# A change to a kernel

A Trainium2 kernel in raw Bass. Each change is traced through the code before it is run; then its result is given, and at the end why.

## The inputs

From the reference program:

~~~python
D_MODEL = 1024
BATCH = 1
SEQ = 256
DEPTH = 1
MLA_HEADS = 8
MLA_Q_RANK = 384
MLA_KV_RANK = 256
MLA_NOPE_DIM = 128
MLA_ROPE_DIM = 64
MLA_V_DIM = D_MODEL // MLA_HEADS
ROPE_THETA = 10000.0
Q_BLOCK = 128
DIL_GROUPS = ((128, 1), (512, 4), (2048, 16))
DIL_HEADS = 8
DIL_HEAD_DIM = D_MODEL // DIL_HEADS
N_DIL_HEADS = len(DIL_GROUPS) * DIL_HEADS
REL_BUCKETS = 32
REL_MAX_DIST = 1024
N_EXPERTS = 16
EC_CAPACITY_FACTOR = 2
D_FF_EXPERT = 2 * D_MODEL
N_BRANCHES = 2
NORM_EPS = 1e-6
NEG_INF = -1e30
COLS_DIL = len(DIL_GROUPS) * 3 * DIL_HEADS * DIL_HEAD_DIM
SPLIT_SIZES = (MLA_Q_RANK, MLA_KV_RANK, MLA_ROPE_DIM, COLS_DIL, N_BRANCHES * D_MODEL)
D_IN = sum(SPLIT_SIZES)
DEPTH_2 = 2
N_MIXERS = 2
N_SSD_LAYERS = (DEPTH_2 + N_MIXERS - 1) // N_MIXERS
N_LRU_LAYERS = DEPTH_2 // N_MIXERS
SSD_EXPAND = 2
SSD_D_INNER = SSD_EXPAND * D_MODEL
SSD_HEADDIM = 64
SSD_HEADS = SSD_D_INNER // SSD_HEADDIM
SSD_GROUPS = 4
SSD_HPG = SSD_HEADS // SSD_GROUPS
SSD_D_STATE = 128
def setup_inputs(seed=0):
    out = dict(first_inputs(seed))
    for name, value in second_inputs(seed + 1).items():
        if name != "x":
            out[name + "_2"] = value
    return out
def setup_inputs(seed=0):
    import zlib
    import numpy as np
    out = dict(_drawn_inputs(seed))
    spreads = {}
    factors = {'g_norm_mix': 6.433,
     'g_q_lat': 8.0,
     'g_kv_lat': 8.0,
     'g_norm_ffn': 3.61,
     'ssd_conv_b_2': 3.615,
     'lru_b_in_2': 2.698,
     'lru_conv_b_2': 2.911,
     'lru_b_gx_2': 26.328,
     'lru_b_ga_2': 46.653,
     'lru_b_out_2': 3.82,
     'ffn_conv_b_2': 4.27}
    for name, (base, spread) in spreads.items():
        noise = np.random.default_rng([zlib.crc32(name.encode()), seed]).standard_normal(out[name].shape)
        drawn = base * np.exp(spread * noise) if base else spread * noise
        out[name] = __import__('jax').numpy.asarray(drawn.astype(out[name].dtype))
    for name, factor in factors.items():
        out[name] = (out[name] * factor).astype(out[name].dtype)
    return out
~~~

## The kernel

This version passes the check below. Parts that the changes do not touch are left out, as marked.

~~~python
from contextlib import ExitStack
import concourse.bass as bass
from concourse import mybir
F32 = mybir.dt.float32
BF16 = mybir.dt.bfloat16
I32 = mybir.dt.int32
ALU = mybir.AluOpType
ACT = mybir.ActivationFunctionType
AX = mybir.AxisListType
P = 128
T = 256
TC = T // P
D = 1024
KD = D // P
# ... lines 15 to 24 left out
DIL_SCALE = 128.0 ** -0.5
# ... lines 26 to 34 left out
SSD_IN, SSD_H, SSD_G = 2048, 32, 4
NZ, NX = 16, 24
# ... lines 37 to 51 left out
def column_map():
    at, pieces, tile = {}, [], 0
# ... lines 54 to 66 left out
    return at, pieces, tile
COL, PIECES, N_TILES = column_map()
EARLY = len(ROW_TILES[0])
CONST = {"ident": (0, 128), "tri": (128, 128), "ones": (256, 128), "after": (384, 128),
         "rot": (512, 128), "iota": (640, 256), "freq": (896, 1), "eps": (897, 1), "token": (898, 1),
         "same_expert": (899, 16), "bucket_row": (915, 1)}
N_CONST = 916
RING_A, RING_MOE, RING_TAIL = 4, 9, 6
SLOT = 4096
MOE_SLOT = (4, 5, 1, 2, 6, 7, 8, 3, 0)
# ... lines 77 to 83 stand in the diff
    out = ["ada"] * 4 + ["mla_in"] * 2 + ["gates", "uq", "uq", "ukv"] + ["gates"] * 3
    for j in range(18):
        out.append("dil")
        if ada_after(j) is not None:
# ... lines 88 to 93 left out
class Stream:
    def __init__(self):
        self.pos, self.slots, self.need, self.frees, self.incs, self.first = {}, {}, {}, {}, {}, {}
# ... lines 97 to 134 left out
ST = Stream()
# ... lines 136 to 146 left out
def proj_done(sems, used, t):
    name, j, _, is_last = A_TILES[t]
    if is_last:
        return used, ST.pos[name][j] + 1
    return sems["pj_ps"], sum(not x[3] for x in A_TILES[:t + 1])
TILES = {"ssd_z": [4] * 4, "ssd_x": [4] * 6, "lru_in": [4] * 5, "lru_g": [NL]}
def tile_done(sems, used, sem, phases, t):
    plain = 0
    for name in phases:
        for j, n in enumerate(TILES[name]):
            if t < n:
                if t == n - 1:
                    return used, ST.first[name] + j + 1
                return sems[sem], plain + t + 1
            t -= n
            plain += n - 1
# ... lines 163 to 169 stand in the diff
             ("ssd2", 4, 512), ("ssd3", 4, 512), ("mix_post0", 8, D), ("ffn_pre0", 8, D),
             ("ffn_post0", 8, D), ("mix_pre1", 8, D), ("mix_post1", 8, D), ("ffn_pre1", 8, D),
             ("ffn_post1", 8, D)]
    out, done = {}, 0
# ... lines 174 to 178 left out
NORM = norm_list()
SEMS = ["x_loaded", "pos_loaded", "bias_in", "const_loaded", "early_loaded", "small_loaded", "router_in",
        "rows_t", "cols_ready", "x_t", "x_ready", "cond_ready", "ada_row", "ada_col", "mod_ready",
        "pos_chain", "rope_ready", "pos_done", "bias_hot", "bias_dve", "bias_fold", "near_ready", "far_t", "far_bt", "far_ps", "far_hot", "far_out", "far_ready", "sq_ready", "ss_ps",
        "std_ready", "rstd_ready", "h_ready", "h1_act", "h1_dve", "pj_ps", "pj_ev", "rot_ps", "rope_tmp", "rope_out",
        "s_ps", "s_read", "max_chain", "nmx_ready", "p_exp", "rden_ready", "p_norm", "pt_ps", "pt_ev",
        "o_ps", "o_ev", "o_read", "g_ready", "oa_gated", "mix_tmp", "mix_ready", "x1_ps", "x_new", "h2_part",
        "wr_zero", "lgt_ps", "lgt_ev", "lg_ps", "rt_chain", "nrmx_ready", "lg_exp", "aff_ready", "aft_ps",
        "h2t_ps", "h2t_ready", "diag_ready", "selb_ps", "sel_ready", "gi_in", "gi_ps", "gi_ready",
# ... lines 188 to 194 stand in the diff
        "zb_ready"]
def program(nc, A, out):
    with ExitStack() as ctx:
        def sb(name, n, dt=F32):
            return ctx.enter_context(nc.sbuf_tensor(name, [P, n], dt))
        s = {n: ctx.enter_context(nc.semaphore(n)) for n in SEMS}
        slot_in = [ctx.enter_context(nc.semaphore(f"slot_in{i}")) for i in range(RING_MOE)]
        used = ctx.enter_context(nc.semaphore("used"))
# ... lines 203 to 205 left out
        xT_ = sb("xT", KD * T)
        hT_ = sb("hT", KD * T)
        so_ = sb("so", 2 * KD * T)
# ... lines 209 to 211 left out
        zb = sb("zb", P, BF16)
        PS = ctx.enter_context(nc.psum_tensor("PS", [P, 8, 512], F32))
# ... lines 214 to 216 left out
        ident, ones, tri, after, rot = (cst(n) for n in ("ident", "ones", "tri", "after", "rot"))
        tri_ones = const[:, 128:384]
        iota, freq, eps, token, same_expert, bucket_row = (
            cst(n) for n in ("iota", "freq", "eps", "token", "same_expert", "bucket_row"))
        sq_, oa_ = so_[:, 0:KD * T], so_[:, KD * T:2 * KD * T]
        xT, hT, sq, oaT = (t.rearrange("p (k t) -> p k t", t=T) for t in (xT_[:, :], hT_[:, :], sq_, oa_))
        mixT = sq
        def slot(i, k, n, base=0):
            return arena[:, i * SLOT + base:i * SLOT + base + k * n].rearrange("p (k n) -> p k n", n=n)
        def view(tile, at, k, n):
            return tile[:, at:at + k * n].rearrange("p (k n) -> p k n", n=n)
# ... lines 228 to 233 left out
        dskip = tiny[:, 256:272]
        dtb, alog = tiny[:, 272:304], tiny[:, 304:336]
        dt_, da, dts, dtz, dtw = (view(tiny, 336 + 64 * i, 2, 32) for i in range(5))
# ... lines 237 to 281 left out
        comb = so_[:, :].rearrange("p (e t) -> p e t", t=T)
        h2tok = view(arena, MISC, 2, D)
        sel = view(arena, MISC + 2048, 2, 512)
        ye = arena[:, MISC + 3072:MISC + 4096]
        diag = arena[0:16, MISC + 4096:MISC + 4608]
        htr, sg, hd = (hT_[:, 512 * i:512 * i + 512] for i in range(3))
        xe = hT_[:, 1536:1792]
        big = arena[:, S6:S6 + 17408]
        zs, xbc = view(big, 0, NZ, T), view(big, 4096, NX, T)
# ... lines 291 to 298 stand in the diff
        fgl = [big[:, 4112 + T * i:4112 + T * i + T] for i in range(4)]
        fam = view(big, 5136, 8, T)
        xout = view(big, 8192, 2, D)
        perm = "p (l a r) -> p r a l"
# ... lines 303 to 319 left out
        ssd_w_in, ssd_w_out = krows(A["ssd_w_in_2"][0]), krows(A["ssd_w_out_2"][0])
# ... lines 321 to 330 left out
        def _(sp):
            def load(name, j, dst, src):
                if ST.frees[name][j]:
                    sp.wait_ge(used, ST.frees[name][j])
                sp.dma_start(dst, src).then_inc(slot_in[ST.slots[name][j]], 16)
            def at(name, j, k, n, base=0):
                return slot(ST.slots[name][j], k, n, base)
# ... lines 338 to 374 left out
            def expert_panel(e, j, r):
                si = MOE_SLOT[r]
                if j < 8:
                    src = (w_gate, w_up)[j // 4][:, bass.ds(e, 1), 2 * (j % 4):2 * (j % 4) + 2, :].rearrange("p o k n -> p (o k) n")
                    dst = slot(si, 2, 2048)
                else:
                    src = w_down[:, bass.ds(4 * e + j - 8, 1), :, :].rearrange("p o k n -> p (o k) n")
                    dst = slot(si, 4, D)
                sp.dma_start(dst, src).then_inc(slot_in[si], 16)
# ... lines 384 to 393 left out
            for q in range(1, RING_MOE):
                phys = MOE_SLOT[q]
                if phys < RING_A:
                    sp.wait_ge(used, ST.moe_frees[q])
                elif phys == 5:
# ... lines 399 to 403 left out
            with sp.Fori(0, 5) as i:
                for v in range(36):
                    sp.wait_ge(used, 36 * i + p0 + v + 1)
                    expert_panel(3 * i + (9 + v) // 12, (9 + v) % 12, v % RING_MOE)
# ... lines 408 to 418 stand in the diff
                up, down = krows(A["ffn_w_up_2"][layer]), krows(A["ffn_w_down_2"][layer])
                q0 = ST.first[name]
                def part(i, j):
                    b, kind = 2 * i + j // 3, j % 3
                    if kind < 2:
                        sp.dma_start(slot(TAIL_SLOT[j], 8, 512), up[:, :, bass.ds(512 * b + kind * D_FF, 512)]
                                     ).then_inc(slot_in[TAIL_SLOT[j]], 16)
                    else:
                        sp.dma_start(slot(TAIL_SLOT[j], 4, D), down[:, bass.ds(4 * b - 4, 4), :]).then_inc(slot_in[TAIL_SLOT[j]], 16)
                for j in (0, 1, 3, 4, 5):
                    if ST.frees[name][j]:
                        sp.wait_ge(used, ST.frees[name][j])
                    part(0, j)
                with sp.Fori(1, 4) as i:
                    for j in range(6):
                        sp.wait_ge(used, q0 + 6 * i + j - 5)
                        part(i, j)
                sp.wait_ge(used, q0 + 19)
                sp.dma_start(slot(TAIL_SLOT[0], 4, D), down[:, 28:32, :]).then_inc(slot_in[TAIL_SLOT[0]], 16)
# ... lines 438 to 442 left out
            sp.dma_start(slot(g, NL, P, NL * P), lru_ga).then_inc(slot_in[g], 16)
# ... lines 444 to 450 left out
            sp.wait_ge(s["out_stored"], 16 * TC)
        @block.gpsimd
        def _(pool):
            pool.memset(zb[:, :], 0.0).then_inc(s["zb_ready"], 1)
            pool.memset(wr[:, :, N_EXP:32], 0.0).then_inc(s["wr_zero"], 1)
            pool.wait_ge(s["x_new"], 16)
            pool.memset(pads[:, :, 0:3], 0.0).then_inc(s["pads_zero"], 1)
# ... lines 458 to 465 left out
        def _(act):
# ... lines 467 to 476 left out
            def cols_copy(b, tiles):
                for t in tiles:
                    n = used_rows(t)
                    ins = act.activation(cols[:, P * t:P * t + n], PS[:, b, P * (t % 4):P * (t % 4) + n], ACT.Copy)
# ... lines 481 to 488 left out
            def squares(name, src, ready, dst=sq, bias_col=None):
                for p in range((NORM[name][1] + 1) // 2):
                    if ready:
                        sem, v = ready(p)
                        act.wait_ge(s[sem], v)
                    n = min(2, NORM[name][1] - 2 * p)
                    if bias_col is None:
                        ins = act.activation(dst[:, 2 * p:2 * p + n, :], src(p, n), ACT.Square)
                    else:
                        for u in range(n):
                            c = bias_col + 2 * p + u
                            ins = act.activation(dst[:, 2 * p + u, :], src(p, n)[:, u, :], ACT.Square,
                                                 bias=cols[:, c:c + 1])
                    ins.then_inc(s["sq_ready"], 1)
            def root(name):
                i, _, width, _ = NORM[name]
                act.wait_ge(s["ss_ps"], i + 1)
                if i:
                    act.wait_ge(s["rstd_ready"], i)
                act.activation(stdt[:, :], PS[:, norm_bank(name), 0:T], ACT.Sqrt, bias=eps,
                               scale=1.0 / width).then_inc(s["std_ready"], 1)
            def norm_act(name, src, ready, first=(), bias_col=None):
                for sem, v in first:
                    act.wait_ge(s[sem], v)
                act.wait_ge(s["ss_ps"], NORM[name][0])
                squares(name, src, ready, sq, bias_col)
                root(name)
# ... lines 516 to 570 left out
            def exps(a):
# ... lines 572 to 575 left out
                for c in range(TC):
                    src = PS[:, 2 * (a % 2), T * c:T * c + T] if a < 8 else prob[a % 2][:, c, :]
# ... lines 578 to 630 left out
            for k in range(KD):
                act.wait_ge(s["h2_part"], k // 2 + 1)
                act.activation(hT[:, k, :], hT[:, k, :], ACT.Identity, bias=mod[:, 24 + k:25 + k],
                               scale=A2[:, k:k + 1]).then_inc(s["h_ready"], 1)
            act.activation(tiny[:, 119:120], eps, ACT.Exp)
            act.wait_ge(s["lgt_ps"], 1)
            act.activation(lgT, PS[:, 0, 0:T], ACT.Copy).then_inc(s["lgt_ev"], 1)
            def token_copy(b):
                act.wait_ge(s["h2t_ps"], b + 1)
                act.activation(h2tok[:, b // 2, :].rearrange("p (k m) -> p m k", k=KD)[:, 64 * (b % 2):64 * (b % 2) + 64, :],
                               PS[:, 4 + b, :].rearrange("p (m k) -> p m k", k=KD),
                               ACT.Copy).then_inc(s["h2t_ready"], 1)
# ... lines 643 to 650 left out
            def expert_act(e):
                act.wait_ge(s["xg_ps"], e + 1)
                act.activation(xe, PS[:, 0, 0:T], ACT.Copy).then_inc(s["xe_ev"], 1)
                act.wait_ge(used, p0 + 12 * e + 4)
                act.wait_ge(s["hd_done"], e + 1)
                act.activation(sg, PS[:, 1, :], ACT.Silu).then_inc(s["sg_done"], 1)
                act.wait_ge(s["ht_ps"], e + 1)
                act.activation(htr, PS[:, 3, :], ACT.Copy).then_inc(s["ht_ev"], 1)
                act.wait_ge(used, p0 + 12 * e + 12)
                act.activation(ye[:, 0:512], PS[:, 4, :], ACT.Copy).then_inc(s["ye_a"], 1)
            expert_act(0)
            with act.Fori(1, N_EXP) as e:
                expert_act(e)
# ... lines 664 to 695 stand in the diff
                up0, pz = 32 * layer, 1 + 4 + (5 * layer)
                act.wait_ge(s["pads_zero"], pz)
                with act.Fori(0, 4) as i:
                    for u in range(8):
# ... lines 700 to 703 left out
                        else:
                            act.wait_ge(used, q0 + 6 * i + 3 * fb + 2)
                        act.wait_ge(s["conv_done"], n + 1)
                        act.activation(fpad[nt][:, :, 2:2 + T],
                                       PS[:, nt, :].rearrange("p (a b) -> p a b", a=2),
                                       ACT.Copy).then_inc(s["up_ev"], 1)
# ... lines 710 to 714 left out
            act.activation(lam_b, lam_b, ACT.Exp, scale=-1.0).then_inc(s["lam_act"], 1)
# ... lines 716 to 719 left out
            for t in range(NL):
                act.wait_ge(*tile_done(s, used, "ly_ps", ["lru_in"], t))
# ... lines 722 to 724 left out
            for t in range(NL, 2 * NL):
                act.wait_ge(*tile_done(s, used, "ly_ps", ["lru_in"], t))
# ... lines 727 to 731 left out
            for h in range(NL):
                act.wait_ge(*tile_done(s, used, "lg_gate_ps", ["lru_g"], h))
# ... lines 734 to 756 left out
        def _(pe):
            def arrived(name, j):
                pe.wait_ge(slot_in[ST.slots[name][j]], ST.need[name][j])
            def tile(dst, pairs, last_sem=None, inc=1, norm=None):
                dsts = dst if isinstance(dst, list) else [dst]
                n = len(pairs) // len(dsts)
                for i, (l, r) in enumerate(pairs):
                    if norm:
                        pe.wait_ge(s["h_ready"], NORM[norm][3] + i + 1)
                    mm = pe.matmul(dsts[i // n], l, r, start=(i % n == 0), stop=(i % n == n - 1))
                if last_sem is not None:
                    mm.then_inc(last_sem, inc)
                return mm
# ... lines 770 to 777 left out
            def norm_pe(name):
                pe.wait_ge(s["std_ready"], NORM[name][0])
                square_sum(name, sq)
# ... lines 781 to 999 left out
            for q in range(4):
                a0 = 8 + 2 * q
                for i in range(9):
# ... lines 1003 to 1017 left out
                    if p % 2:
                        j = ada_after(p // 2)
                        if j is not None:
                            ada_rows(j)
                        if p // 2 == 4:
                            ada_turn(1)
# ... lines 1024 to 1039 stand in the diff
                for (name, j), chunks, moving, waits in parts:
                    arrived(name, j)
                    w = slot(ST.slots[name][j], 4, D)
                    for k in range(chunks):
                        for sem, v in waits(k):
                            pe.wait_ge(sem, v)
                        for n in range(KD):
                            mm = pe.matmul(PS[:, 4 + n // 2, T * (n % 2):T * (n % 2) + T], w[:, k, P * n:P * n + P],
                                           moving(k), start=False, stop=False, skip_group_check=True)
                    mm.then_inc(used, ST.incs[name][j])
                close_rows()
            def out_mm(k, n):
                w = slot(ST.slots["out"][k // 4], 4, D)
                return pe.matmul(PS[:, 4 + n // 2, T * (n % 2):T * (n % 2) + T], w[:, k % 4, P * n:P * n + P],
                                 mixT[:, k, :], start=False, stop=False, skip_group_check=True)
# ... lines 1055 to 1059 left out
            for k in range(6):
# ... lines 1061 to 1065 left out
                if k == 3:
                    mm.then_inc(used, ST.incs["out"][0])
# ... lines 1068 to 1070 left out
            for b in range(4):
# ... lines 1072 to 1074 left out
                if b == 3:
                    mm.then_inc(used, ST.incs["out"][1])
                close_bank(b).then_inc(s["x1_ps"], 1)
# ... lines 1078 to 1080 left out
            hr = NORM["ffn1"][3]
            pe.wait_ge(s["router_in"], 16)
            pe.wait_ge(s["wr_zero"], 1)
            for k in range(KD):
                pe.wait_ge(s["h_ready"], hr + k + 1)
                g = k % 4
                mm = pe.matmul(PS[32 * g:32 * g + 32, 0, 0:T], wr[:, k, :], hT[:, k, :], start=(k < 4), stop=(k >= 4),
                               skip_group_check=True)
# ... lines 1089 to 1115 left out
            def expert(e, v0, rounds, first):
# ... lines 1117 to 1142 left out
                for pi in range(4):
# ... lines 1144 to 1150 left out
                    mm.then_inc(used, 1)
# ... lines 1152 to 1168 left out
            norm_pe("final")
            norm_pe("mix_pre0")
            def panel_tiles(name, j, todo, ps_sem, norm=None):
                arrived(name, j)
                for n, (dst, pairs, waits) in enumerate(todo):
                    for sem, v in waits:
                        pe.wait_ge(sem, v)
                    if n < len(todo) - 1:
# ... lines 1177 to 1249 stand in the diff
                pe.wait_ge(s["std_ready"], NORM[norm][0] + 1)
                for b in range(4):
                    pe.matmul(PS[:, 4 + b, :], zb[0:1, 0:P], zb[0:1, 0:1].broadcast_to([1, 512]), start=True, stop=False,
                              skip_group_check=True)
                def up_block(i, fb, more):
                    for half in range(2):
                        j = 3 * fb + half
                        pe.wait_ge(slot_in[TAIL_SLOT[j]], ST.need[name][j] + 16 * i)
                        for n in range(4):
# ... lines 1259 to 1261 left out
                            for k in range(KD):
                                if not more and n == half == 0:
                                    pe.wait_ge(s["h_ready"], hr + k + 1)
# ... lines 1265 to 1269 left out
                        mm.then_inc(used, ST.incs[name][1] if not more and half else 1)
                def down_block(i, fb, j, loads):
# ... lines 1272 to 1278 left out
                    mm.then_inc(used, 1)
# ... lines 1280 to 1298 left out
                panel_tiles("lru_in", j, [
                    (PS[:, n, 0:T], [(w[:, k, P * n:P * n + P], hT[:, k, :]) for k in range(KD)],
                     [(s["ly_ready"], 4 * j + n - 3)] if j else []) for n in range(4)], s["ly_ps"],
                    None if j else "mix_pre1")
# ... lines 1303 to 1330 left out
        def _(dve):
# ... lines 1332 to 1336 left out
            def ts(o, i, a, b, f, g=None):
                if g is None:
                    return dve.tensor_scalar(o, i, a, None, f)
                return dve.tensor_scalar(o, i, a, b, f, g)
            def stt(o, i, a, j, f, g, **kw):
                return dve.scalar_tensor_tensor(out=o, in0=i, scalar=a, in1=j, op0=f, op1=g, **kw)
            def tt(o, a, b, f):
                return dve.tensor_tensor(o, a, b, f)
# ... lines 1345 to 1398 left out
            def bias_add(n, part=None):
# ... lines 1400 to 1406 left out
                at = 0
                for g in range(2):
                    for h in heads:
# ... lines 1410 to 1412 left out
                        if n % N_BUCKETS:
                            ins = stt(o, hot, value, o, ALU.mult, ALU.add)
                        elif g == 0:
                            ins = stt(o, hot, value, dmask[:, :, 0:T], ALU.mult, ALU.add)
                        else:
                            ins = ts(o, hot, value, None, ALU.mult)
# ... lines 1419 to 1421 left out
            def bias_fold(h0):
                dve.wait_ge(s["bias_dve"], N_BUCKETS * (h0 // 4 + 1))
                dve.wait_ge(s["far_ready"], 1)
                for h in range(h0, h0 + 4):
                    for c in range(TC):
                        third = far[:, c, h, :].rearrange("p (o j) -> p o j", o=1).broadcast_to([P, 8, 16])
                        ins = tt(bias[h][:, c, T + P:512].rearrange("p (b j) -> p b j", j=16),
                                 dmask[:, c, T + P:512].rearrange("p (b j) -> p b j", j=16), third, ALU.add)
                link("bias_fold", ins)
                for h in range(h0, h0 + 4):
                    ins = tt(bias[h][:, :, T + 64:T + P], bias[h][:, :, T:T + 64], dmask[:, :, T + 64:T + P], ALU.add)
                link("bias_fold", ins)
                for h in range(h0, h0 + 4):
                    ins = tt(bias[h][:, :, T:T + 64], bias[h][:, :, T:T + 64], dmask[:, :, T:T + 64], ALU.add)
# ... lines 1436 to 1440 left out
            def modulation(g):
                dve.wait_ge(s["ada_col"], g + 1)
                src = PS[:, 7, :].rearrange("p (n q r) -> p q n r", n=4, r=32)[:, :, :, 0]
                b0 = COL["b_ada"] + 16 * g
# ... lines 1445 to 1461 left out
            def norm_dve(name, src, dst, gain, wait=()):
                i, chunks, width, base = NORM[name]
                dve.wait_ge(s["h_ready"], base)
                for sem, v in wait:
                    dve.wait_ge(s[sem], v)
                rms(name)
                for k in range(chunks):
                    stt(dst(k), src(k), gain(k), rstd[:, :], ALU.mult, ALU.mult).then_inc(s["h_ready"], 1)
# ... lines 1470 to 1491 left out
            def max_part(a):
# ... lines 1493 to 1501 left out
                for c in range(TC):
                    ins = stt(p[:, c, :], PS[:, 2 * (a % 2) + c, :], DIL_SCALE, bias[a - 8][:, c, :], ALU.mult, ALU.add)
# ... lines 1504 to 1507 left out
            def norm_part(a):
# ... lines 1509 to 1512 left out
                for c in range(TC):
                    ins = ts(prob[a % 2][:, c, 0:w], prob[a % 2][:, c, 0:w], rden[:, a % 2, c:c + 1], None, ALU.mult)
# ... lines 1515 to 1575 left out
            for c in range(TC):
                ins = ts(aff[:, c, :], lg[:, c, :], rrec[:, c:c + 1], None, ALU.mult)
# ... lines 1578 to 1619 left out
            def gain_of(name, off=0):
                return lambda k: cols[:, COL[name] + off + k:COL[name] + off + k + 1]
            i, chunks, width, base = NORM["final"]
# ... lines 1623 to 1643 left out
            def log1p_series(z, y, w, sem):
                link(sem, ts(z, y, 2.0, None, ALU.add))
                link(sem, dve.reciprocal(z, z))
                link(sem, tt(z, z, y, ALU.mult))
                link(sem, tt(y, z, z, ALU.mult))
                link(sem, ts(w, y, 1.0 / 17, 1.0 / 15, ALU.mult, ALU.add))
                for n in (13, 11, 9, 7, 5, 3, 1):
                    link(sem, tt(w, w, y, ALU.mult))
                    link(sem, ts(w, w, 1.0 / n, None, ALU.add))
                link(sem, tt(w, w, z, ALU.mult))
                link(sem, ts(w, w, 2.0, None, ALU.mult))
            dc = "dt_chain"
            dve.wait_ge(used, ST.first["ssd_dt"] + 1)
            for c in range(TC):
                link(dc, tt(dts[:, c, :], PS[:, 4, 32 * c:32 * c + 32], dtb, ALU.add))
            stt(dtz, dts, -1.0, dts, ALU.mult, ALU.min).then_inc(s["dt_ready"], 1)
            dve.wait_ge(s["dt_act"], 2)
            log1p_series(dt_, dtz, dtw, dc)
            link(dc, ts(dts, dts, 0.0, None, ALU.max))
# ... lines 1663 to 1717 stand in the diff
                        ts(hT[:, k, :], src, bias(k), gain(k), ALU.add, ALU.mult).then_inc(s["m_ev"], 1)
                rms(name)
                dve.wait_ge(s["m_ev"], 8 * (rows_done - 1))
                both = rstd[:, :].rearrange("p (o t) -> p o t", o=1).broadcast_to([P, 2, T])
                for p in range(4):
                    tt(hT[:, 2 * p:2 * p + 2, :], hT[:, 2 * p:2 * p + 2, :], both, ALU.mult).then_inc(s["h_ready"], 2)
                    dve.wait_ge(s["h_ready"], base + 2 * p + 2)
                    tt(xT[:, 2 * p:2 * p + 2, :], xT[:, 2 * p:2 * p + 2, :], hT[:, 2 * p:2 * p + 2, :],
                       ALU.add).then_inc(s["x_new"], 2)
            def ffn_dve(name, layer):
# ... lines 1728 to 1731 left out
                with dve.Fori(0, 4) as i:
                    for u in range(9):
                        if u < 8:
# ... lines 1735 to 1738 left out
                            for half in range(2):
                                def col(base, ft=ft, half=half):
                                    return cols[:, bass.ds(ft + base + 32 * half, 1)]
                                o, src = fcv[nt][:, half, :], fpad[nt][:, half, :]
# ... lines 1743 to 1861 left out
~~~

## The check

Each version is built for the chip and then run in the instruction-level simulator with its race detector on. The run must end, and the outputs must be finite and agree with the reference within bounds. A version can fail by a data race, a semaphore race, a deadlock, NaN or inf, wrong values, a read of memory that it has not written, or a refusal by the build. The simulator fills memory that was never written with NaN and refuses most reads of bytes that still belong to an earlier tile. The race detector takes semaphore waits and drains, with what follows from them, as order. Queue order serves between TensorE's matmuls and transposes, except in the row-tile case below; on another engine it does not order a compute instruction's write after an earlier compute instruction's read, whatever the distance. It also counts as data races, when nothing orders them, two engines on one PSUM bank and 32-partition quadrant, reads included; two matmuls from different row tiles of one tiling mode into one bank and quadrant; and two Pool instructions in which different Q7 cores both read or both write the same 16 partitions, the cores being counted from each operand's start partition. A wait on an engine's compute instruction covers its earlier compute instructions. Most reads of SBUF or PSUM bytes last written under another tensor's name are refused, padding included.

## Change 1, to the kernel above

~~~diff
--- before.py
+++ after.py
@@ -77,7 +77,7 @@
 TAIL_SLOT = (2, 3, 0, 4, 5, 1)
 N_MISC = 8688
 N_PANELS = 12 * N_EXP
-TAIL = [("ssd_z", 4), ("ssd_dt", 1), ("ssd_x", 6), ("ssd_out", 4), ("ffn0", 25), ("lru_in", 5),
+TAIL = [("ssd_dt", 1), ("ssd_x", 6), ("ssd_z", 4), ("ssd_out", 4), ("ffn0", 25), ("lru_in", 5),
         ("lru_g", 1), ("lru_out", 3), ("ffn1", 25)]
 LOOPED = ("ffn0", "ffn1")
 def early_stream():
@@ -163,7 +163,7 @@
     raise AssertionError(phases)
 PIECE0 = {}
 def norm_bank(name):
-    return 3 if "post" in name or name in ("lat_q", "ffn1") else 7
+    return 3 if "post" in name and name != "mix_post0" or name in ("lat_q", "ffn1") else 7
 def norm_list():
     order = [("mix1", 8, D), ("lat_q", 3, Q_RANK), ("lat_kv", 2, KV_RANK), ("ffn1", 8, D),
              ("final", 8, D), ("mix_pre0", 8, D), ("ssd0", 4, 512), ("ssd1", 4, 512),
@@ -188,7 +188,8 @@
         "comb_ready", "xg_ps", "xe_ev", "sg_done", "hd_done", "ht_ps", "ht_ev", "ye_a", "ye_b", "y_ps", "y_acc",
         "row_ps", "z_ps", "z_ready", "xc_ev",
         "cv_chain", "cv_done", "xbc_ready", "dt_chain", "dt_act", "dt_ready", "xst_ps", "xdt_ready",
-        "cb_ps", "cb_ready", "td_ready", "d_ps", "e_ready", "m_ready", "yh_ps", "yg_tmp", "yg_ready",
+        "cb_ps", "cb_ready", "da_ready", "cs_ps", "cs_ready", "d_ps", "d_ready", "e_ready", "m_ready", "yh_ps", "yg_tmp",
+        "zs_ready", "yg_ready",
         "m_ev", "up_ps", "up_ev", "conv_tmp", "conv_g", "conv_done", "gelu_done", "am_ready", "ly_ps",
         "ly_ready", "lcv_chain", "lcv_done", "lg_gate_ps", "lsig", "lam_chain", "lam_act", "lam_ready",
         "la_act", "lb_chain", "lb_sqrt", "lh_ready", "out_ps", "out_ev", "out_stored", "pads_zero",
@@ -291,8 +292,9 @@
         xdt = view(big, 10240, 2, SSD_IN)
         cb = view(big, 14336, SSD_G, 384)
         pads = view(big, 15872, 4, 259)
-        td = [sq_[:, 384 * i:384 * i + 384] for i in range(4)]
-        em = [oa_[:, 384 * i:384 * i + 384] for i in range(3)]
+        em = [view(so_, 1024 + 768 * i, 2, 384) for i in range(3)]
+        csT, da2 = so_[0:64, 3328:3584], view(so_, 3584, 2, 64)
+        cs = view(so_, 3712, 2, SSD_H)
         yb, xb, gx, ga, la, lt = (view(big, 2560 * i, NL, T) for i in range(6))
         fpad = [view(big, 516 * i, 2, 258) for i in range(4)]
         fcv = [view(big, 2064 + 512 * i, 2, T) for i in range(4)]
@@ -408,11 +410,11 @@
             for q in range(N_PANELS - 3, N_PANELS):
                 sp.wait_ge(used, p0 + q - RING_MOE + 1)
                 expert_panel(q // 12, q % 12, q % RING_MOE)
-            for j in range(4):
-                load("ssd_z", j, at("ssd_z", j, 8, 512), ssd_w_in[:, :, 512 * j:512 * j + 512])
             load("ssd_dt", 0, at("ssd_dt", 0, 8, 32), ssd_w_in[:, :, 5120:5152])
             for j in range(6):
                 load("ssd_x", j, at("ssd_x", j, 8, 512), ssd_w_in[:, :, 512 * j + 2048:512 * j + 2560])
+            for j in range(4):
+                load("ssd_z", j, at("ssd_z", j, 8, 512), ssd_w_in[:, :, 512 * j:512 * j + 512])
             for j in range(4):
                 load("ssd_out", j, at("ssd_out", j, 4, D), ssd_w_out[:, 4 * j:4 * j + 4, :])
             def ffn_stream(name, layer):
@@ -664,32 +666,48 @@
             norm_act("final", x_piece, lambda p: ("y_acc", 8 * (N_EXP - 1) + 2 * p + 2))
             norm_act("mix_pre0", x_piece, x_at(16))
             act.wait_ge(s["pads_zero"], 1)
-            for t in range(NZ):
-                act.wait_ge(*tile_done(s, used, "z_ps", ["ssd_z"], t))
-                act.activation(zs[:, t, :], PS[:, t % 4, 0:T], ACT.Silu).then_inc(s["z_ready"], 1)
             act.wait_ge(s["dt_ready"], 1)
             act.activation(dtz, dtz, ACT.Exp).then_inc(s["dt_act"], 1)
             act.activation(alog, alog, ACT.Exp).then_inc(s["dt_act"], 1)
+            def conv_silu(t):
+                act.wait_ge(s["cv_done"], t + 1)
+                act.activation(xbc[:, t, :], xbc[:, t, :], ACT.Silu).then_inc(s["xbc_ready"], 1)
             for t in range(NX):
-                act.wait_ge(*tile_done(s, used, "z_ps", ["ssd_z", "ssd_x"], NZ + t))
+                act.wait_ge(*tile_done(s, used, "z_ps", ["ssd_x"], t))
                 if t >= 4:
                     act.wait_ge(s["cv_done"], t - 3)
-                act.activation(pads[:, t % 4, 3:3 + T], PS[:, t % 4, 0:T], ACT.Copy).then_inc(s["xc_ev"], 1)
+                act.activation(pads[:, t % 4, 3:3 + T], PS[:, t % 3, 0:T], ACT.Copy).then_inc(s["xc_ev"], 1)
                 if t >= 1:
-                    act.wait_ge(s["cv_done"], t)
-                    act.activation(xbc[:, t - 1, :], xbc[:, t - 1, :], ACT.Silu).then_inc(s["xbc_ready"], 1)
-            act.wait_ge(s["cv_done"], NX)
-            act.activation(xbc[:, NX - 1, :], xbc[:, NX - 1, :], ACT.Silu).then_inc(s["xbc_ready"], 1)
-            for h in range(SSD_H):
-                act.wait_ge(s["d_ps"], h + 1)
-                if h >= 3:
-                    act.wait_ge(s["yh_ps"], h - 2)
-                act.activation(em[h % 3], PS[:, 4 + h % 3, 0:384], ACT.Exp).then_inc(s["e_ready"], 1)
-            for g in range(SSD_G):
-                norm_act(f"ssd{g}", lambda p, n, g=g: zs[:, 4 * g + 2 * p:4 * g + 2 * p + 2, :],
-                         lambda p, g=g: ("yg_ready", 4 * g + 2 * p + 2))
+                    conv_silu(t - 1)
+            conv_silu(NX - 1)
+            def z_copy(t):
+                act.wait_ge(*tile_done(s, used, "z_ps", ["ssd_x", "ssd_z"], NX + t))
+                act.activation(zs[:, t, :], PS[:, t % 3, 0:T], ACT.Copy).then_inc(s["z_ready"], 1)
+            def group_squares(g):
+                act.wait_ge(s["ss_ps"], NORM[f"ssd{g}"][0])
+                squares(f"ssd{g}", lambda p, n: zs[:, 4 * g + 2 * p:4 * g + 2 * p + 2, :],
+                        lambda p: ("yg_ready", 4 * g + 2 * p + 2))
+            z_copy(0)
+            for i in range(NZ):
+                act.wait_ge(s["d_ready"], i + 1)
+                act.activation(em[i % 3], em[i % 3], ACT.Exp).then_inc(s["e_ready"], 1)
+                if i % 4 == 3 and i >= 7:
+                    group_squares(i // 4 - 1)
+                if i + 1 < NZ:
+                    z_copy(i + 1)
+                if i % 4 == 2:
+                    g = i // 4
+                    act.wait_ge(s["z_ready"], 4 * g + 4)
+                    act.activation(zs[:, 4 * g:4 * g + 4, :], zs[:, 4 * g:4 * g + 4, :], ACT.Silu
+                                   ).then_inc(s["zs_ready"], 1)
+                if i % 4 == 0 and i >= 8:
+                    root(f"ssd{i // 4 - 2}")
+            root("ssd2")
+            group_squares(3)
+            root("ssd3")
             def post_act(name, bias_col=None, rows_done=0):
-                norm_act(name, lambda p, n: PS[:, 4 + p, :].rearrange("p (a b) -> p a b", a=2), None,
+                b0 = 0 if name == "mix_post0" else 4
+                norm_act(name, lambda p, n: PS[:, b0 + p, :].rearrange("p (a b) -> p a b", a=2), None,
                          [("row_ps", rows_done - 1)], bias_col)
             def ffn_act(name, layer):
                 q0 = ST.first[name]
@@ -1024,16 +1042,16 @@
                         if p // 2 == 9:
                             ada_turn(2)
             dil_turn(15)
-            def open_rows():
+            def open_rows(b0=4):
+                for b in range(b0, b0 + 4):
+                    pe.matmul(PS[:, b, :], zb[0:1, 0:P], zb[0:1, 0:1].broadcast_to([1, 512]), start=True, stop=False,
+                              skip_group_check=True)
+            def close_bank(b, b0=4):
+                return pe.matmul(PS[:, b0 + b, :], zb[0:1, 0:P], zb[0:1, 0:1].broadcast_to([1, 512]), start=False,
+                                 stop=True, skip_group_check=True)
+            def close_rows(b0=4):
                 for b in range(4):
-                    pe.matmul(PS[:, 4 + b, :], zb[0:1, 0:P], zb[0:1, 0:1].broadcast_to([1, 512]), start=True, stop=False,
-                              skip_group_check=True)
-            def close_bank(b):
-                return pe.matmul(PS[:, 4 + b, :], zb[0:1, 0:P], zb[0:1, 0:1].broadcast_to([1, 512]), start=False,
-                                 stop=True, skip_group_check=True)
-            def close_rows():
-                for b in range(4):
-                    mm = close_bank(b)
+                    mm = close_bank(b, b0)
                 mm.then_inc(s["row_ps"], 1)
             def row_product(parts, n_row):
                 open_rows()
@@ -1177,73 +1195,109 @@
                         tile(dst, pairs, ps_sem, norm=norm if n == 0 else None)
                     else:
                         tile(dst, pairs, used, ST.incs[name][j])
-            for j in range(4):
-                w = slot(ST.slots["ssd_z"][j], 8, 512)
-                panel_tiles("ssd_z", j, [
-                    (PS[:, n, 0:T], [(w[:, k, P * n:P * n + P], hT[:, k, :]) for k in range(KD)],
-                     [(s["z_ready"], 4 * j + n - 3)] if j else []) for n in range(4)], s["z_ps"],
-                    None if j else "mix_pre0")
             w = slot(ST.slots["ssd_dt"][0], 8, 32)
             arrived("ssd_dt", 0)
             for c in range(TC):
-                mm = tile(PS[:, 4, 32 * c:32 * c + 32], [(hT[:, k, P * c:P * c + P], w[:, k, :]) for k in range(KD)])
+                mm = tile(PS[:, 4, 32 * c:32 * c + 32], [(hT[:, k, P * c:P * c + P], w[:, k, :]) for k in range(KD)],
+                          norm=None if c else "mix_pre0")
             mm.then_inc(used, ST.incs["ssd_dt"][0])
+            def ssd_tile(t):
+                name, j = ("ssd_x", t // 4) if t < NX else ("ssd_z", (t - NX) // 4)
+                if t % 4 == 0:
+                    arrived(name, j)
+                if 3 <= t < NX + 3:
+                    pe.wait_ge(s["xc_ev"], t - 2)
+                elif t >= NX + 3:
+                    pe.wait_ge(s["z_ready"], t - 2 - NX)
+                w = slot(ST.slots[name][j], 8, 512)
+                mm = tile(PS[:, t % 3, 0:T], [(w[:, k, P * (t % 4):P * (t % 4) + P], hT[:, k, :]) for k in range(KD)])
+                if t % 4 == 3:
+                    mm.then_inc(used, ST.incs[name][j])
+                else:
+                    mm.then_inc(s["z_ps"], 1)
+            def x_turn(q):
+                for c in range(TC):
+                    b = 2 * q + c
+                    pe.wait_ge(s["xbc_ready"], 4 * q + 4)
+                    if b >= 2:
+                        pe.wait_ge(s["xdt_ready"], b - 1)
+                    for u in range(4):
+                        mm = pe.transpose(PS[:, 5 + c, P * u:P * u + P], xbc[:, 4 * q + u, P * c:P * c + P], ident)
+                    mm.then_inc(s["xst_ps"], 1)
             for j in range(6):
-                w = slot(ST.slots["ssd_x"][j], 8, 512)
-                panel_tiles("ssd_x", j, [
-                    (PS[:, n, 0:T], [(w[:, k, P * n:P * n + P], hT[:, k, :]) for k in range(KD)],
-                     [(s["xc_ev"], 4 * j + n - 3)] if j else [(s["z_ready"], 13 + n)]) for n in range(4)], s["z_ps"])
-            pe.wait_ge(s["xc_ev"], NX)
-            for b in range(8):
-                c, q = b // 4, b % 4
-                pe.wait_ge(s["xbc_ready"], 4 * q + 4)
-                if b >= 4:
-                    pe.wait_ge(s["xdt_ready"], b - 3)
-                for u in range(4):
-                    mm = pe.transpose(PS[:, b % 4, P * u:P * u + P], xbc[:, 4 * q + u, P * c:P * c + P], ident)
-                mm.then_inc(s["xst_ps"], 1)
+                for n in range(4):
+                    ssd_tile(4 * j + n)
+                if 1 <= j <= 4:
+                    x_turn(j - 1)
+                if j == 3:
+                    pe.wait_ge(s["da_ready"], 1)
+                    pe.matmul(PS[0:64, 7, 0:T], da2[:, 0, :], tri_ones, start=True, stop=False, skip_group_check=True)
+                    pe.matmul(PS[0:64, 7, P:T], da2[:, 1, :], tri, start=False, stop=True, skip_group_check=True)
+                    pe.matmul(PS[:, 7, 256:288], tri, da[:, 0, :], start=True, stop=True)
+                    pe.matmul(PS[:, 7, 288:320], tri, da[:, 1, :], start=True, stop=False)
+                    pe.matmul(PS[:, 7, 288:320], ones, da[:, 0, :], start=False, stop=True).then_inc(s["cs_ps"], 1)
+            ssd_tile(NX)
             pe.wait_ge(s["xbc_ready"], NX)
+            pe.wait_ge(s["xdt_ready"], 8)
+            pe.wait_ge(s["cs_ready"], 2)
             for g in range(SSD_G):
-                pe.wait_ge(s["xdt_ready"], 5 + g)
                 B_, C_ = xbc[:, 16 + g, :], xbc[:, 20 + g, :]
-                pe.matmul(PS[:, g, 0:T], B_[:, 0:P], C_, start=True, stop=True)
-                pe.matmul(PS[:, g, T:384], B_[:, P:T], C_[:, P:T], start=True, stop=True).then_inc(s["cb_ps"], 1)
-            def decay(h):
-                pe.wait_ge(s["td_ready"], 2 * h + 2)
-                if h >= 3:
-                    pe.wait_ge(s["e_ready"], h - 2)
-                b = 4 + h % 3
-                t_ = td[h % 4]
-                pe.matmul(PS[:, b, 0:T], after, t_[:, 0:T], start=True, stop=False, skip_group_check=True)
-                pe.matmul(PS[:, b, P:T], ones, t_[:, T:384], start=False, stop=True, skip_group_check=True)
-                pe.matmul(PS[:, b, T:384], after, t_[:, T:384], start=True, stop=True,
-                          skip_group_check=True).then_inc(s["d_ps"], 1)
-            def head_out(h):
-                pe.wait_ge(s["m_ready"], h + 1)
-                tt = h // 2
-                if h == 0:
+                pe.matmul(PS[:, 4 + g, 0:T], B_[:, 0:P], C_, start=True, stop=True)
+                pe.matmul(PS[:, 4 + g, T:384], B_[:, P:T], C_[:, P:T], start=True, stop=True).then_inc(s["cb_ps"], 1)
+            def decay(p):
+                if p == 0:
+                    pe.wait_ge(s["cb_ready"], 4)
+                if p >= 2:
+                    pe.wait_ge(s["d_ready"], p - 1)
+                for u in range(2):
+                    h, r = 2 * p + u, slice(32 * u, 32 * u + 32)
+                    mm = pe.matmul(PS[:, 4 + u, T * (p % 2):T * (p % 2) + T],
+                                   ident[r, 32 * u + h:32 * u + h + 1].broadcast_to([32, P]), csT[r, :],
+                                   start=True, stop=True)
+                    mm.then_inc(s["d_ps"], 1)
+            def head_out(p):
+                pe.wait_ge(s["m_ready"], p + 1)
+                if p == 0:
                     pe.wait_ge(s["cb_ready"], 2 * SSD_G)
-                if tt >= 4 and h % 2 == 0:
-                    pe.wait_ge(s["yg_tmp"], tt - 3)
-                r = slice(64 * (h % 2), 64 * (h % 2) + 64)
-                m = em[h % 3]
-                pe.matmul(PS[r, tt % 4, 0:T], xdt[:, 0, 64 * h:64 * h + 64], m[:, 0:T], start=True, stop=False,
-                          skip_group_check=True)
-                pe.matmul(PS[r, tt % 4, P:T], xdt[:, 1, 64 * h:64 * h + 64], m[:, T:384], start=False, stop=True,
-                          skip_group_check=True).then_inc(s["yh_ps"], 1)
-            pe.wait_ge(s["dt_ready"], 1)
-            for h in range(SSD_H + 2):
-                if h < SSD_H:
-                    decay(h)
-                if h >= 2:
-                    head_out(h - 2)
-            for g in range(SSD_G):
-                norm_pe(f"ssd{g}")
-            pe.wait_ge(s["std_ready"], NORM["ssd3"][0] + 1)
-            pe.wait_ge(s["e_ready"], SSD_H)
+                if p >= 2:
+                    pe.wait_ge(s["yg_tmp"], p - 1)
+                m, at = em[p % 3], T * (p % 2)
+                for u in range(2):
+                    h = 2 * p + u
+                    pe.matmul(PS[64 * u:64 * u + 64, 6, at:at + T], xdt[:, 0, 64 * h:64 * h + 64], m[:, u, 0:T],
+                              start=True, stop=False, skip_group_check=True)
+                for u in range(2):
+                    h = 2 * p + u
+                    mm = pe.matmul(PS[64 * u:64 * u + 64, 6, at + P:at + T], xdt[:, 1, 64 * h:64 * h + 64],
+                                   m[:, u, T:384], start=False, stop=True, skip_group_check=True)
+                mm.then_inc(s["yh_ps"], 1)
+            for i in range(NZ):
+                decay(i)
+                if i + 1 < NZ:
+                    ssd_tile(NX + i + 1)
+                if i >= 2:
+                    head_out(i - 2)
+                if i % 4 == 3 and i >= 7:
+                    norm_pe(f"ssd{i // 4 - 1}")
+            pe.wait_ge(s["z_ready"], NZ)
+            open_rows(0)
             hr = NORM["ssd0"][3]
-            row_product([(("ssd_out", j), 4, (lambda k, j=j: zs[:, 4 * j + k, :]),
-                          (lambda k, j=j: [(s["h_ready"], hr + 4 * j + k + 1)])) for j in range(4)], 1)
+            for k in range(NZ):
+                j = k // 4
+                if k % 4 == 0:
+                    arrived("ssd_out", j)
+                w = slot(ST.slots["ssd_out"][j], 4, D)
+                pe.wait_ge(s["h_ready"], hr + k + 1)
+                for n in range(KD):
+                    mm = pe.matmul(PS[:, n // 2, T * (n % 2):T * (n % 2) + T], w[:, k % 4, P * n:P * n + P],
+                                   zs[:, k, :], start=False, stop=False, skip_group_check=True)
+                if k % 4 == 3:
+                    mm.then_inc(used, ST.incs["ssd_out"][j])
+                if k < 2:
+                    head_out(14 + k)
+                if k == 6:
+                    norm_pe("ssd3")
+            close_rows(0)
             def ffn_pe(name, layer, norm):
                 q0 = ST.first[name]
                 hr = NORM[norm][3]
@@ -1663,55 +1717,80 @@
             link(dc, tt(dt_, dts, dtw, ALU.add))
             for c in range(TC):
                 link(dc, stt(da[:, c, :], dt_[:, c, :], -1.0, alog, ALU.mult, ALU.mult))
+            for c in range(TC):
+                ins = dve.tensor_copy(da2[:, c, :].rearrange("p (r h) -> p r h", r=2),
+                                      da[:, c:c + 1, :].broadcast_to([P, 2, SSD_H]))
+            ins.then_inc(s["da_ready"], 1)
+            def x_dt(q):
+                for c in range(TC):
+                    dve.wait_ge(s["xst_ps"], 2 * q + c + 1)
+                    tt(xdt[:, c, 512 * q:512 * q + 512].rearrange("p (h n) -> p h n", n=64),
+                       PS[:, 5 + c, :].rearrange("p (h n) -> p h n", n=64),
+                       dt_[:, c, 8 * q:8 * q + 8].rearrange("p (h o) -> p h o", o=1).broadcast_to([P, 8, 64]),
+                       ALU.mult).then_inc(s["xdt_ready"], 1)
             for t in range(NX):
                 dve.wait_ge(s["xc_ev"], t + 1)
                 conv4(t, pads[:, t % 4, :], xbc[:, t, :], "ssd_conv_w_2", NX, "ssd_conv_b_2", t,
                       "cv_chain").then_inc(s["cv_done"], 1)
-            for b in range(8):
-                c, q = b // 4, b % 4
-                dve.wait_ge(s["xst_ps"], b + 1)
-                tt(xdt[:, c, 512 * q:512 * q + 512].rearrange("p (h n) -> p h n", n=64),
-                   PS[:, b % 4, :].rearrange("p (h n) -> p h n", n=64),
-                   dt_[:, c, 8 * q:8 * q + 8].rearrange("p (h o) -> p h o", o=1).broadcast_to([P, 8, 64]),
-                   ALU.mult).then_inc(s["xdt_ready"], 1)
-            for g in range(SSD_G):
+                if t >= 7 and t % 4 == 3 and t < 20:
+                    x_dt(t // 4 - 1)
+                if t == 18:
+                    dve.wait_ge(s["cs_ps"], 1)
+                    dve.tensor_copy(csT, PS[0:64, 7, 0:T]).then_inc(s["cs_ready"], 1)
+                    dve.tensor_copy(cs, PS[:, 7, 256:320].rearrange("p (c h) -> p c h", c=TC)
+                                    ).then_inc(s["cs_ready"], 1)
+            def mask_cb(g):
                 dve.wait_ge(s["cb_ps"], g + 1)
-                tt(cb[:, g, 0:T], PS[:, g, 0:T], tri_ones, ALU.mult).then_inc(s["cb_ready"], 1)
-                tt(cb[:, g, T:384], PS[:, g, T:384], tri, ALU.mult).then_inc(s["cb_ready"], 1)
-            dve.wait_ge(s["cb_ready"], 2 * SSD_G)
-            def td_part(h):
-                if h >= 4:
-                    dve.wait_ge(s["d_ps"], h - 3)
-                ts(td[h % 4][:, 0:T], tri_ones, da[:, 0, h:h + 1], None, ALU.mult).then_inc(s["td_ready"], 1)
-                ts(td[h % 4][:, T:384], tri, da[:, 1, h:h + 1], None, ALU.mult).then_inc(s["td_ready"], 1)
-            def m_part(h):
-                dve.wait_ge(s["e_ready"], h + 1)
-                tt(em[h % 3], em[h % 3], cb[:, h // 8, :], ALU.mult).then_inc(s["m_ready"], 1)
+                tt(cb[:, g, 0:T], PS[:, 4 + g, 0:T], tri_ones, ALU.mult).then_inc(s["cb_ready"], 1)
+                tt(cb[:, g, T:384], PS[:, 4 + g, T:384], tri, ALU.mult).then_inc(s["cb_ready"], 1)
+            def span(p):
+                if p >= 3:
+                    dve.wait_ge(s["yh_ps"], p - 2)
+                if p == 0:
+                    dve.wait_ge(s["cs_ready"], 2)
+                for u in range(2):
+                    h, at = 2 * p + u, T * (p % 2)
+                    dve.wait_ge(s["d_ps"], h + 1)
+                    ts(em[p % 3][:, u, 0:T], PS[:, 4 + u, at:at + T], cs[:, 0, h:h + 1], 0.0, ALU.subtract, ALU.min)
+                    ins = ts(em[p % 3][:, u, T:384], PS[:, 4 + u, at + P:at + T], cs[:, 1, h:h + 1], 0.0,
+                             ALU.subtract, ALU.min)
+                ins.then_inc(s["d_ready"], 1)
+            def weigh(p):
+                dve.wait_ge(s["e_ready"], p + 1)
+                if p == 0:
+                    dve.wait_ge(s["cb_ready"], 2 * SSD_G)
+                g = p // 4
+                tt(em[p % 3], em[p % 3], cb[:, g:g + 1, :].broadcast_to([P, 2, 384]), ALU.mult
+                   ).then_inc(s["m_ready"], 1)
             def y_part(t):
-                dve.wait_ge(s["yh_ps"], 2 * t + 2)
-                stt(xbc[:, t, :], xbc[:, t, :], dskip[:, t:t + 1], PS[:, t % 4, 0:T], ALU.mult,
+                dve.wait_ge(s["yh_ps"], t + 1)
+                stt(xbc[:, t, :], xbc[:, t, :], dskip[:, t:t + 1], PS[:, 6, T * (t % 2):T * (t % 2) + T], ALU.mult,
                     ALU.add).then_inc(s["yg_tmp"], 1)
                 dve.wait_ge(s["yg_tmp"], t + 1)
+                dve.wait_ge(s["zs_ready"], t // 4 + 1)
                 tt(zs[:, t, :], zs[:, t, :], xbc[:, t, :], ALU.mult).then_inc(s["yg_ready"], 1)
-            td_part(0)
-            td_part(1)
-            for h in range(SSD_H + 4):
-                if h + 2 < SSD_H:
-                    td_part(h + 2)
-                if 1 <= h <= SSD_H:
-                    m_part(h - 1)
-                if h >= 4 and h % 2 == 1:
-                    y_part((h - 4) // 2)
+            def group_norm(g):
+                norm_dve(f"ssd{g}", lambda k: zs[:, 4 * g + k, :], lambda k: zs[:, 4 * g + k, :],
+                         gain_of("ssd_norm_2", 4 * g), [("yg_ready", 4 * g + 4)])
             for g in range(SSD_G):
-                norm_dve(f"ssd{g}", lambda k, g=g: zs[:, 4 * g + k, :], lambda k, g=g: zs[:, 4 * g + k, :],
-                         gain_of("ssd_norm_2", 4 * g), [("yg_ready", 16)])
+                mask_cb(g)
+            for i in range(NZ + 3):
+                if i < NZ:
+                    span(i)
+                if 1 <= i <= NZ:
+                    weigh(i - 1)
+                if i >= 3:
+                    y_part(i - 3)
+                if i % 4 == 1 and i >= 9:
+                    group_norm(i // 4 - 2)
+            group_norm(3)
             def post_dve(name, gain, rows_done, bias=None):
-                base = NORM[name][3]
+                base, b0 = NORM[name][3], 0 if name == "mix_post0" else 4
                 dve.wait_ge(s["h_ready"], base)
                 for k in range(KD):
                     if k % 2 == 0:
                         dve.wait_ge(s["sq_ready"], PIECE0[name] + k // 2 + 1)
-                    src = PS[:, 4 + k // 2, T * (k % 2):T * (k % 2) + T]
+                    src = PS[:, b0 + k // 2, T * (k % 2):T * (k % 2) + T]
                     if bias is None:
                         ts(hT[:, k, :], src, gain(k), None, ALU.mult).then_inc(s["m_ev"], 1)
                     else:
~~~

### Trace

1. Hunks in order.
- `TAIL`: stream order becomes ssd_dt, ssd_x, ssd_z.
- `norm_bank`: `mix_post0` moves from bank 3 to bank 7.
- `SEMS`: `td_ready` goes; `da_ready`, `cs_ps`, `cs_ready`, `d_ready`, `zs_ready` come.
- Views in `so_`: `em` at 1024, 1792, 2560 (768 each), `csT` 3328:3584, `da2` 3584:3712, `cs` 3712:3776.
- SP: the ssd_z loads follow ssd_x.
- ScalarE: x tiles read from bank `t % 3`; `z_copy`, Exp on `em`, grouped Silu, squares and roots are interleaved; `post_act` takes `b0`.
- `open_rows`, `close_bank`, `close_rows` take `b0`.
- TensorE: `ssd_tile` (banks 0-2), `x_turn` (5, 6), cumulative sums (7), cb (4-7), `decay` (4, 5), `head_out` (6), ssd_out (0-3).
- VectorE: `da2` copies, `x_dt`, `mask_cb`, `span`, `weigh`, `y_part`, `group_norm`, `post_dve` with `b0`.

2. Layout. `so_` holds 4096 floats and the last new view ends at 3776. `sq` is `so_[:, 0:2048]`, but an ssd norm has 4 chunks and writes 0:1024, below `em[0]`. The 8-chunk squares of `mix_post0` cover `em[0]` and part of `em[1]`, and they wait for `row_ps`, which follows the last `head_out`. All names lie in one tensor, `so`.

3. `tile_done` with `["ssd_x", "ssd_z"]`. For t = 24 the six x panels leave plain = 18, so the wait is `z_ps` >= 19. `ssd_tile` increments `z_ps` for 18 x tiles, and tile 24 gives 19. For t = 27 the wait is `used` at `first["ssd_z"] + 1`. The counts agree.

4. Banks 0-2. Tile t reuses the bank of tile t-3. `xc_ev >= t - 2` covers the copy of t-3 for t = 3..26 (26 asks 24, the total). For t = 27, `z_ready >= 1` covers `z_copy(0)` of tile 24, bank 0. For t = 39 it asks 13, which is `z_copy(12)`, tile 36, bank 0. `open_rows(0)` follows `z_ready >= 16`. Bank 3 has no SSD user before that.

5. `x_turn` and `x_dt`. `x_turn(0)` follows tile 7 and needs `xbc_ready` 4; `conv_silu(3)` runs at ScalarE trip 4. `x_dt(0)` runs at VectorE trip 7. `x_turn(1)`, b = 2, waits `xdt_ready >= 1`, the read of bank 5; b = 3 waits 2, bank 6. `x_dt(3)` at trip 19 brings the total to 8. No cycle arises.

6. Cumulative sums in bank 7. The first matmul starts columns 0:256 on partitions 0-63 and the second accumulates on 128:256. The Trainium skill, PSUM, states that a starting matmul clears the written-bits of the bank and leaves the data. The third and fourth matmuls therefore keep the finished `csT` values, and the fifth adds onto the fourth. The `da2` copies read `da` behind `link(dc, ...)`, whose body is left out. `da_ready` is on the last copy and covers the first. The cb matmuls into banks 4-7 wait for `xdt_ready` 8 and `cs_ready` 2, which close banks 5, 6 and 7; bank 4's read by the `dts` adds precedes those VectorE instructions.

7. `decay` operands. u = 0 reads partitions 0:32, u = 1 reads 32:64 with column `32 + h`, at most 63, so `ident` selects row 32 + h, the second copy of head h in `csT`. The two row tiles write banks 4 and 5, never the same bank.

8. `decay` against `span`, first trip. `decay(0)` waits `cb_ready >= 4`, the reads of groups 0 and 1 in banks 4 and 5, and raises `d_ps` to 1 and 2. `span(0)` waits `d_ps >= 1`, reads `PS[:, 4, 0:256]` and `PS[:, 4, 128:256]`, then waits `d_ps >= 2`, reads bank 5, and raises `d_ready` to 1.

9. Second trip: what holds `decay(1)` back? p = 1 meets neither `p == 0` nor `p >= 2`. Between the two calls TensorE runs only `ssd_tile(25)`, with `xc_ev >= 23`, a ScalarE count from before the loop. `decay(1)` then writes `PS[:, 4, 256:512]` and `PS[:, 5, 256:512]` on all 128 partitions. `span(0)` reads columns 0:256 of the same banks on all partitions. `span(0)` waits on `d_ps` 1 and 2, `cs_ready` 2 only, none of which follows `decay(1)`; `decay(1)` waits on nothing that follows `span(0)`. The bytes are disjoint, but the check counts two engines on one bank and quadrant. The Trainium skill, PSUM, says that another address in the same bank and quadrant still collides. These accesses are unordered: a bank conflict between TensorE and VectorE.

10. Middle and last trips. `decay(7)` waits `d_ready >= 6`, the end of `span(5)`, while `span(6)` reads the other half of banks 4 and 5. `head_out(4)` before it waits `m_ready >= 5`, from `weigh(4)` at VectorE trip 5, ahead of `span(6)`. `ssd_tile(31)` waits `z_ready >= 5`, `z_copy(4)`, after `d_ready >= 4`. None covers `span(6)`. `decay(15)` waits 14 and meets `span(14)` alike.

11. Bank 6. `head_out(0)` waits `cb_ready >= 8`. `head_out(1)` waits `m_ready >= 2`, `weigh(1)` at VectorE trip 2, and writes columns 256:512. `y_part(0)` at trip 3 waits `yh_ps >= 1` and reads columns 0:256 of bank 6. `span(3)` before it also asks only 1 of `yh_ps`, and its `d_ps` waits (7 and 8) come from `decay(3)`, issued before `head_out(1)`. `yg_tmp >= p - 1` guards the same half only. This is a second unordered pair on one bank, met later.

12. Could a deadlock come first? Before `decay(1)` TensorE needs `xbc_ready` 24, `xdt_ready` 8, `cs_ready` 2 and `cb_ready` 4. VectorE waits `cs_ps` at trip 18; TensorE issues it after tile 15, `x_turn(2)` and `da_ready`, all reachable before trip 18 (`x_turn(2)` needs `xdt_ready` 3 and 4, given at trip 11). `mask_cb` follows trip 23. Every wait up to the conflict can be met. The bookkeeping in `Stream` for the new panel order is left out.

13. Remaining places. In the loop the Silu of group g waits `z_ready >= 4g + 4` at trip 4g + 2, just after `z_copy(4g + 3)`, its own engine's count. `y_part(0)` needs `zs_ready` 1 from ScalarE trip 2, which needs `d_ready` 3 and tile 27, whose wait is `z_ready` 1. `em[p % 3]` is rewritten after `yh_ps >= p - 2`. `norm_pe("ssd0")` at TensorE trip 7 needs squares from ScalarE trip 7, which need `yg_ready` 4 from VectorE trip 6, which needs `head_out(3)` from TensorE trip 5. That chain moves forward. Operands: each VectorE instruction has one PSUM tensor input, and the `ts` calls pair an SBUF pointer scalar with an immediate.

14. Weighing. The pair in step 9 lacks an ordering wait on every schedule, rests on printed lines only, and comes at the second trip of the decay loop. The bank 6 pair of step 11 follows it. No earlier fault was found in the printed lines. The run is expected to stop with a data race, a PSUM bank conflict on banks 4 and 5 between `decay(1)` and `span(0)`.

Verdict before the run: it fails with a data race (chance of passing: 4 in 100).

### Result

The version failed with a data race.

~~~text
PsumBankConflict: PSUM bank conflict (core 0): DVE READ(PS) and the earlier PE WRITE(PS) both use PSUM bank 4, partitions 0-31, and nothing orders them: the earlier instruction is PE instruction #3643 and engine DVE is only synchronized with PE instructions through #3633.
Prior Instruction I-4615 :  PE Matmult out=[dt.float32@PS_set+2304:[[4096, 128], [1, 256]]] in=[dt.float32@so_set+3328:[[4096, 32], [1, 256]], dt.float32@const_set+2:[[916, 32], [0, 128]]] start_tensor_calc=True stop_tensor_calc=True tile_size=(32, 128) tile_position=(0, 0)  update:S[d_ps]++1
Current Instruction I-8026 : DVE TensorScalarPtr wait:S[d_ps]>=1 out=[dt.float32@so_set+1024:[[4096, 128], [1, 256]]] in=[dt.float32@PS_set+2048:[[4096, 128], [1, 256]], dt.float32@so_set+3712:[[4096, 128], [1, 1]], 0] op0=AluOpType.subtract reverse0=False op1=AluOpType.min reverse1=False apply_transpose=False is_tensor_scalar_addr=False is_scalar_tensor_tensor=False is_tensor_tensor_scan=False negate_second_output=False 
~~~

## Trying a fix

Step 9 found this. The DVE TensorScalarPtr at `d_ps` >= 1 is `span(0)`; the earlier PE Matmult (`const` column 2, PS+2304) is `decay(1)`, instruction #3643, while DVE is synchronized only through #3633. `p >= 2` with `p - 1` protects a column half; bank 4 needs the previous span. Step 11's `yg_tmp` wait has the same slip in bank 6.

~~~diff
--- before.py
+++ after.py
@@ -1248,6 +1248,6 @@
                 if p == 0:
                     pe.wait_ge(s["cb_ready"], 4)
-                if p >= 2:
-                    pe.wait_ge(s["d_ready"], p - 1)
+                if p >= 1:
+                    pe.wait_ge(s["d_ready"], p)
                 for u in range(2):
                     h, r = 2 * p + u, slice(32 * u, 32 * u + 32)
@@ -1260,6 +1260,6 @@
                 if p == 0:
                     pe.wait_ge(s["cb_ready"], 2 * SSD_G)
-                if p >= 2:
-                    pe.wait_ge(s["yg_tmp"], p - 1)
+                if p >= 1:
+                    pe.wait_ge(s["yg_tmp"], p)
                 m, at = em[p % 3], T * (p % 2)
                 for u in range(2):
~~~

`decay(p)` now follows `span(p - 1)`, and `head_out(p)` follows the PSUM read of `y_part(p - 1)`, so each bank has one engine at a time. The risk is a cycle: `head_out(p)` at TensorE trip p + 2 needs VectorE trip p + 2, whose `span(p + 2)` needs only the `decay` issued just before. The tail also moves forward. A hidden fault in the new panel order or left-out lines remains possible. Chance of passing: 82 in 100.

The patched version passed the check.

The run shows that with the two waits the check finds no race and no cycle; it was not run on a chip. The patch cures the fault, giving up the overlap of `decay(p)` with `span(p - 1)` and of `head_out(p)` with `y_part(p - 1)`. The bank 6 hunk was not tested alone. The forecast's "needs only the `decay` issued just before" is false: `span(p + 2)` also waits `yh_ps >= p`, given by `head_out(p - 1)`.

## Why change 1 failed

The Trainium skill, PSUM, gives the rule: two engines on one bank and quadrant collide even at disjoint columns. On a chip such an overlap raises `PSUM_COLLISION` and can give the reader wrong data, so the harm is real (not run). Before the change `decay(h)` used bank `4 + h % 3` and waited `e_ready >= h - 2`, ScalarE's last read of that whole bank, so a wait three heads back was enough.

The trace in hindsight. The trace's forecast was right, and step 9 decided it. One remark in step 13 is too wide: not every VectorE instruction has a PSUM tensor input. `weigh` and the `da2` copies have none, so the rule kept is at most one.

Step 6 rested on the left-out body of `link`, step 12 on `Stream`, and step 13 on `square_sum`. The patched version passed the whole check, so none of them hides a fault that the check finds.

The bank 6 pair of step 11 was not reached in the failing run, and the patched version orders it; a run with that pair alone was not made.

To carry over. When a change double-buffers between TensorE and another engine in two column halves of one PSUM bank, check that waits order each write against every access that the other engine makes to either half on the same quadrants. A wait for the trip two back guards only the half about to be reused; by itself it is enough when the two buffers lie in different banks or different quadrants.
